# A change to a kernel

A Trainium2 kernel in raw Bass. Each change is traced through the code before it is run; then its result is given, and at the end why.

## The inputs

From the reference program:

~~~python
D_MODEL = 1024
BATCH = 1
SEQ = 512
DEPTH = 1
GRID_W = 64
CTX_LEN = 256
N_MIXERS = 4
EPS = 1e-6
N_MOD = 6
FNET_GROUPS = 4
FNET_GROUP_DIM = D_MODEL // FNET_GROUPS
NA_HEADS = 16
NA_HEAD_DIM = D_MODEL // NA_HEADS
NA_WIN_ROWS = 8
NA_WIN_COLS = 16
SG_CHUNK = 128
SG_GROUPS = 4
SG_DIM = D_MODEL
SG_GROUP_DIM = SG_DIM // SG_GROUPS
ATT_HEADS = 16
ATT_KV_HEADS = 4
ATT_GROUP = ATT_HEADS // ATT_KV_HEADS
ATT_HEAD_DIM = D_MODEL // ATT_HEADS
ATT_Q_BLOCK = 128
ROPE_THETA = 10000.0
FFN_DIM = 2816
FFN_CONV = 3
MIX_WIDTH = D_MODEL
RWKV_WIDTH = MIX_WIDTH // 2
POOL_WIDTH = MIX_WIDTH - RWKV_WIDTH
HEAD_SIZE = 64
N_HEADS = RWKV_WIDTH // HEAD_SIZE
D_DECAY_LORA = max(32, int(round(1.8 * RWKV_WIDTH ** 0.5 / 32)) * 32)
D_AAA_LORA = max(32, int(round(1.8 * RWKV_WIDTH ** 0.5 / 32)) * 32)
D_GATE_LORA = max(32, int(round(0.6 * RWKV_WIDTH ** 0.8 / 32)) * 32)
POOL_WINDOWS = (2, 4, 8, 16)
N_POOL_GROUPS = len(POOL_WINDOWS)
RWKV_COLS = sum(SPLIT_SIZES[:6])
def setup_inputs(seed=0):
    out = dict(first_inputs(seed))
    for name, value in second_inputs(seed + 1).items():
        if name != "x":
            out[name + "_2"] = value
    return out
def setup_inputs(seed=0):
    import zlib
    import numpy as np
    out = dict(_drawn_inputs(seed))
    spreads = {}
    factors = {'b_mod': 4.217,
     'g_norm_mix': 8.0,
     'g_norm_ffn': 7.515,
     'b_ffn_conv': 38.191,
     'w_lora_up_2': 7.835,
     'a0_2': 4.908,
     'ln_b_2': 8.0,
     'k_k_2': 3.08}
    for name, (base, spread) in spreads.items():
        noise = np.random.default_rng([zlib.crc32(name.encode()), seed]).standard_normal(out[name].shape)
        drawn = base * np.exp(spread * noise) if base else spread * noise
        out[name] = jnp.asarray(drawn.astype(out[name].dtype))
    for name, factor in factors.items():
        out[name] = (out[name] * factor).astype(out[name].dtype)
    return out
~~~

## The kernel

This version passes the check below. Parts that the changes do not touch are left out, as marked.

~~~python
from contextlib import ExitStack
import numpy as np
import concourse.bass as bass
from concourse import mybir
P = 128
T = 512
D = 1024
KT = D // P
F = 2816
FT = F // P
TT_ = T // P
FG = 256
# ... lines 13 to 17 left out
PAIRS = RW // P
CH = 64
NCH = T // CH
NCP = NCH // 2
# ... lines 22 to 28 left out
SB = 32
NSYS = 2 * NCP
# ... lines 31 to 33 left out
IN_STARTS = [IN_FIRST[name] + P * p for name, p in IN_ORDER]
# ... lines 35 to 43 left out
U_IN = U_DN1 + FT
U_OUT = U_IN + len(IN_STARTS)
U_UP2 = U_OUT + KT
# ... lines 47 to 49 left out
AHEAD = 3
# ... lines 51 to 88 left out
        self.bank, self.AA, self.MBR, self.MK, self.BT, self.KT, self.VT = bank, AA, MBR, MK, BT, KT, VT
        self.GH, self.MT, self.TT, self.X, self.S, self.RP, self.OV = GH, MT, TT, X, S, RP, OV
# ... lines 91 to 100 left out
def systems_of(tile, pair):
    half = tile[:, pair // 2 * 2 * NSYS:(pair // 2 + 1) * 2 * NSYS, :].rearrange("q (h p c) t -> q p h c t", h=2, p=2)
# ... lines 103 to 124 left out
def build(nc, a_vec, a_const, a_mask, a_x, a_xt, a_cs, a_wmod, a_w, a_lora, a_pool, out):
# ... lines 126 to 128 left out
    MUL, ADD, SUB, MAX = ALU.mult, ALU.add, ALU.subtract, ALU.max
    with ExitStack() as ctx:
# ... lines 131 to 215 left out
        norms = fresh("norms", [P, PAIRS, NSYS])
# ... lines 217 to 221 left out
        tri_g = view("tri_g", [P, PAIRS * NSYS, SB], o_hid + 42 * t4)
        tri_t = view("tri_t", [P, PAIRS * NSYS, SB], o_hid + 42 * t4)
        tri_m = view("tri_m", [P, SB, SB], o_hid + 32 * t4)
        tri_x = view("tri_x", [P, SB, SB], o_hid + 34 * t4)
        tri_p = view("tri_p", [P, SB * SB // 4], o_tb)
        off = view("off", [P, PAIRS * NSYS, SB], o_acc)
        def half_set(n, **places):
            def w(name, shape):
                return view(f"{name}{n}", shape, places[name])
            return Buffers(
                bank=4 * n, AA=w("AA", [P, NCP, 2, P]), MBR=w("MBR", [P, NCP, 2, P]), MK=w("MK", [P, 2, NCP, 2, P]),
                BT=w("BT", [P, T]), KT=w("KT", [P, T]), VT=w("VT", [P, T]), GH=w("GH", [P, 2, NSYS, HS]),
                MT=w("MT", [P, NCH, P]), TT=w("TT", [P, NSYS, P]), X=w("X", [P, NSYS, P]), S=w("S", [P, NCH, P]),
# ... lines 235 to 241 left out
        ps = ctx.enter_context(nc.psum_tensor("ps", [P, 8, T], f32))
        sems = {}
        def sem(name):
            if name not in sems:
                sems[name] = ctx.enter_context(nc.semaphore(name))
            return sems[name]
# ... lines 248 to 271 left out
        def _(sp):
# ... lines 273 to 333 left out
            load_through(U_UP0 + 20, U_IN + 6)
            sp.wait_ge(sem("stat"), turn_of("f1"))
            sp.dma_start(sumsq[:, 0:NMASK], a_mask[:, P:P + NMASK]).then_inc(sem("loaded_masks"), 16)
            load_through(U_IN + 6, NU)
# ... lines 338 to 343 left out
        def _(pool):
            def low(u, slot):
                pool.wait_ge(hi_done, u + 1)
                for q in range(LOW_PARTS):
                    c = slice(q * D // LOW_PARTS, (q + 1) * D // LOW_PARTS)
                    ins = nc.gpsimd.tensor_tensor(w_lo[:, slot, c], raw[:, slot, c], w_hi[:, slot, c].bitcast(f32), SUB)
                    ins.then_inc(lo_done if q == LOW_PARTS - 1 else sem("lo_part"), 1)
            def low_through(first, last):
                n = first
                while n % RING and n < last:
                    low(n, n % RING)
                    n += 1
                turns = (last - n) // RING
                if turns > 1:
                    with pool.Fori(0, turns) as i:
                        for j in range(RING):
                            low(i * RING + (n + j), j)
                    n += turns * RING
                while n < last:
                    low(n, n % RING)
                    n += 1
# ... lines 365 to 369 left out
                        pool.wait_ge(s["nx_sum"], m - 1)
                    nc.gpsimd.tensor_tensor(sumsq[:, :], sq_buf[:, 0, :] if m == 1 else sumsq[:, :], sq_buf[:, m, :], ADD).then_inc(s["nx_sum"], 1)
            low_through(0, U_UP1 + AHEAD - 1)
            sum_squares(0)
            low_through(U_UP1 + AHEAD - 1, U_IN + AHEAD - 1)
            sum_squares(1)
            low_through(U_IN + AHEAD - 1, U_IN + 11)
            u_next = U_OUT
            def pooling(g, win):
                def step(ins):
                    n_chain[0] += 1
                    ins.then_inc(sem("pool_chain"), 1)
                    pool.wait_ge(sem("pool_chain"), n_chain[0])
                x = pooled[:, g, :]
                pool.wait_ge(sem("in_read"), IN_ORDER.index(("pool", g)) + 1)
                step(nc.gpsimd.tensor_tensor(pool_b[:, PADW:PADW + 1], x[:, 0:1], ones[:, 0:1], MUL))
                step(nc.gpsimd.tensor_tensor(pool_b[:, PADW + 1:], x[:, 1:T], x[:, 0:T - 1], ADD))
                src, k = pool_b, 2
                while k < win:
                    dst = pool_b if src is not pool_b else pool_c
                    step(nc.gpsimd.tensor_tensor(dst[:, PADW:], src[:, PADW:], src[:, PADW - k:PADW + T - k], ADD))
                    src, k = dst, 2 * k
                inv = inv_count[:, g * PADW:(g + 1) * PADW]
                step(nc.gpsimd.tensor_tensor(src[:, PADW:2 * PADW], src[:, PADW:2 * PADW], inv, MUL))
                step(nc.gpsimd.tensor_tensor(src[:, 2 * PADW:], src[:, 2 * PADW:], inv[:, PADW - 1:PADW].to_broadcast([P, T - PADW]), MUL))
                nc.gpsimd.tensor_tensor(x, src[:, PADW:], x, SUB).then_inc(sem("pooled"), 1)
                pool.wait_ge(sem("pooled"), g + 1)
            n_chain = [0]
            def cleared(t):
                nc.gpsimd.memset(t[:, :, :], 0.0).then_inc(sem("cleared"), 1)
            pool.wait_ge(sem("bc_mm"), PAIRS)
            n_chain[0] += 1
# ... lines 402 to 412 stand in the diff
            cleared(sets[0].TT)
            cleared(sets[0].X)
            cleared(sets[0].S)
            cleared(sets[1].X)
            pool.wait_ge(unit_used, U_OUT)
            cleared(sets[0].MT)
            cleared(sets[1].MT)
            n_step = [0, 0]
            def pair(p):
                pe_did, ve_did, ac_did, _ = step_waits(pool, p)
                b = sets[p % 2]
                def did(name, ins):
                    n_step[p % 2] += 1
                    assert at(PO_STEPS, p, name) == n_step[p % 2]
                    ins.then_inc(pool_step[p % 2], 1)
                yield
                yield
                yield
                if p >= 2:
                    pool.wait_ge(tensor_step[p % 2], at(PE_STEPS, p - 2, "Wb"))
                pool.wait_ge(sem("tri_read"), p // 2 + 1)
                pool.wait_ge(sem("cleared"), cleared_through("MT1") if p < 2 else len(CLEARS))
                if p == 1:
                    pool.wait_ge(pool_step[0], at(PO_STEPS, 0, "X"))
                if p >= 2:
                    pool.wait_ge(sem("pooled"), len(WINDOWS))
                if p == 3:
                    pool.wait_ge(pool_step[0], at(PO_STEPS, 2, "X"))
                for e in (0, 2):
                    r = slice(e * SB, (e + 1) * SB)
                    ins = nc.gpsimd.tensor_copy(b.X[r, :, (e + 1) * SB:(e + 2) * SB].rearrange("q (h c) t -> q h c t", h=2), systems_of(off, p)[r])
                    if e == 0:
                        ins.then_inc(sem("x_half"), 1)
                did("X", ins)
# ... lines 447 to 471 left out
            low_through(u_next, NU)
            f2 = ffn_sems(2)
            for h in range(2):
                x = slice(h * HALF, (h + 1) * HALF)
# ... lines 476 to 481 left out
        def _(act):
            def after(s, n):
                act.wait_ge(s, n)
            def high(u, slot, turn, first=False):
# ... lines 486 to 488 left out
                nc.scalar.activation(w_hi[:, slot, :], raw[:, slot, :], ACT.Copy).then_inc(hi_done, 1)
# ... lines 490 to 493 left out
            def chain(ins):
                n_chain[0] += 1
                ins.then_inc(a_chain, 1)
                act.wait_ge(a_chain, n_chain[0])
            after(sem("loaded_vec"), 16)
            nc.scalar.activation(c_silu, v("c", 0, KT), ACT.Silu).then_inc(sem("c_silu"), 1)
            for t in range(TT_):
                after(sem(f"loaded_x{t}"), 16)
                chain(nc.scalar.activation(junk[:, :], x_tok[:, t, :], ACT.Square, accum_out=x_ss[:, t:t + 1]))
            nc.scalar.activation(x_ss, x_ss, ACT.Sqrt, bias=v("eps"), scale=1.0 / D).then_inc(sem("x_sd"), 1)
            after(sem("loaded_cs"), 16)
            nc.scalar.activation(cs_hi, cs_raw[:, :, :].rearrange("p a b -> p (a b)"), ACT.Copy).then_inc(sem("cs_hi"), 1)
            after(sem("x_rstd"), 1)
            for t in range(TT_):
                nc.scalar.activation(xn_hi[:, t * D:(t + 1) * D], x_tok[:, t, :], ACT.Copy, scale=x_ss[:, t:t + 1]).then_inc(sem("xn_hi"), 1)
            after(sem("cs_lo"), 1)
            for m in range(KT):
                b = 2 * (m % 3)
                after(sem("seq_mm"), m + 1)
                nc.scalar.activation(y_raw[:, m, 0:NCOS], ps[:, b, 0:NCOS], ACT.Copy).then_inc(sem("y_raw"), 1)
                nc.scalar.activation(y_raw[:, m, NCOS:NF], ps[:, b + 1, 0:NSIN], ACT.Copy).then_inc(sem("y_raw"), 1)
            high_n(0)
            after(sem("dc"), 1)
            nc.scalar.activation(y_hi.rearrange("p (m f) -> p m f", f=NF)[:, :, 0], y_dc, ACT.Copy).then_inc(sem("dc_hi"), 1)
            for m in range(KT):
                nc.scalar.activation(y_hi[:, m * NF + 1:(m + 1) * NF], y_raw[:, m, 1:NF], ACT.Copy, scale=gain[:, m:m + 1]).then_inc(sem("y_hi"), 1)
            for t in range(KT):
                after(sem("chan_mm"), t + 1)
                nc.scalar.activation(q_buf[:, t % 2, :], ps[:, 2 * (t % 3) + 1, 0:NSIN], ACT.Copy).then_inc(sem("q_new"), 1)
                after(sem("f_new"), t + 1)
                nc.scalar.activation(act_hi[:, t, :], f_buf[:, t % 2, :], ACT.Copy).then_inc(sem("f_hi"), 1)
                if t % 2 == 1 and t < 2 * AHEAD:
                    high_n((t + 1) // 2)
            def squares(s_new, s_sq, m, dst, ready=None):
# ... lines 528 to 530 left out
                nc.scalar.activation(dst, xT[:, m, :], ACT.Square).then_inc(s_sq, 1)
# ... lines 532 to 543 left out
            for m in range(KT):
# ... lines 545 to 549 left out
                nc.scalar.activation(act_hi[:, m, :], a_buf[:, m % 2, :], ACT.Copy).then_inc(sem("a_hi"), 1)
            def ffn(stage, u_up, u_dn):
                s, done = ffn_sems(stage), stage * FT
                def up_pair(i, first):
                    for q in range(2):
                        j = 2 * i + q
                        for h in range(2):
                            off = u_up + 2 * q + h + AHEAD
                            high(4 * i + off, off % RING, i + off // RING)
# ... lines 559 to 566 left out
                        nc.scalar.activation(hid_hi[:, bass.ds(j * T, T)], g_buf[:, q, :], ACT.Copy).then_inc(s["hid_hi"], 1)
# ... lines 568 to 576 left out
            def next_input(s, m, g):
                after(s["x_new"], m + 1)
                nc.scalar.activation(act_hi[:, m, :], xT[:, m, :], ACT.Copy, scale=v(g, m)).then_inc(s["nx_hi"], 1)
                if m == KT - 1:
                    high_n(U_IN + AHEAD - 1)
# ... lines 582 to 586 left out
            for m in range(KT):
                after(s0["x_new"], m + 1)
                nc.scalar.activation(act_hi[:, m, :], xT[:, m, :], ACT.Copy, scale=g_both[:, m:m + 1]).then_inc(s0["nx_hi"], 1)
# ... lines 590 to 594 left out
            after(sem("mid_ms"), 1)
            nc.scalar.activation(rstd[:, :], rstd[:, :], ACT.Sqrt).then_inc(sem("sd"), 1)
            ffn(1, U_UP1, U_DN1)
            s1 = ffn_sems(1)
            for m in range(KT):
                next_input(s1, m, "g_in")
            root("f1")
            def own_share(name, p, dst):
                i = IN_SHIFTED.index((name, p))
                after(sem("in_read"), IN_ORDER.index((name, p)) + 1)
                if name == "r" and p >= 2:
                    after(sem("r_used"), p - 1)
                if name == "v" and p >= 2:
                    after(sem("bc_mm"), p + 1)
                nc.scalar.activation(dst, pads[:, i % 2, 1:T + 1], ACT.Copy, scale=one_minus_mu[:, i:i + 1]).then_inc(sem("in_part"), 1)
            def in_new(name, p=0):
                after(sem("in_new"), IN_SHIFTED.index((name, p)) + 1)
            def decay_gates(p):
                b = 4 + 2 * (p % 2)
                after(sem("za_mm"), p + 1)
                nc.scalar.activation(rA[:, p, :], ps[:, b, :], ACT.Sigmoid, bias=v("w0", p))
                nc.scalar.activation(rB[:, p, :], ps[:, b + 1, :], ACT.Sigmoid, bias=v("a0", p)).then_inc(sem("za_read"), 1)
            def key_gain(p):
                after(sem("za_read"), p + 1)
                nc.scalar.activation(rBonus[:, p, :], rB[:, p, :], ACT.Identity, bias=one_minus_ka[:, p:p + 1], scale=v("k_a", p)).then_inc(sem("key_gain"), 1)
            def exponentials(p):
                after(sem("cs_ready"), p + 1)
                chain(nc.scalar.activation(pchunk[:, p, :], rR[:, p, CH - 1:T:CH], ACT.Exp, scale=-KAPPA))
                nc.scalar.activation(rK[:, p, :], rR[:, p, :], ACT.Exp, scale=KAPPA)
                nc.scalar.activation(rA[:, p, :], rA[:, p, :], ACT.Exp, scale=-KAPPA).then_inc(sem("exps"), 1)
                nc.scalar.activation(rR[:, p, :], rR[:, p, :], ACT.Exp, scale=-KAPPA).then_inc(sem("exps"), 1)
            def key_square(p):
# ... lines 627 to 633 stand in the diff
                nc.scalar.activation(sq[p].rearrange("q (s k) -> q s k", k=HS), norms[:, p, :].unsqueeze(2).to_broadcast([P, NSYS, HS]), ACT.Copy).then_inc(sem("nr_wide"), 1)
            def gate_out(p):
                after(sem("g_mm"), p + 1)
                nc.scalar.activation(rG[:, p, :], ps[:, 6 + p % 2, :], ACT.Copy).then_inc(sem("g_read"), 1)
            def tri_out(pp):
# ... lines 639 to 650 stand in the diff
                    high_n(U_IN + i + AHEAD)
                name, p = IN_ORDER[i]
                if i == 3:
                    decay_gates(0)
                    decay_gates(1)
                if i == 4:
                    decay_gates(2)
                    decay_gates(3)
                    exponentials(0)
                    exponentials(1)
                if i == 5:
                    gate_out(0)
                    gate_out(1)
                if i == 6:
                    gate_out(2)
                    gate_out(3)
                if i == 7:
                    key_norms()
                    for q in range(PAIRS):
# ... lines 670 to 675 stand in the diff
                if i == 0:
                    in_new("wa")
                    nc.scalar.activation(wa[0:32, 0, :], wa[0:32, 0, :], ACT.Tanh).then_inc(sem("wa_ready"), 1)
                if i == 1:
                    in_new("gx")
                    nc.scalar.activation(gx[:, 0, :], gx[:, 0, :], ACT.Sigmoid).then_inc(sem("g_in"), 1)
                if i == 3:
                    key_square(0)
                if i == 4:
                    key_square(1)
                    key_gain(0)
                    key_gain(1)
# ... lines 688 to 697 stand in the diff
                b = sets[p % 2]
                def did(name, ins):
                    n_step[p % 2] += 1
                    assert at(AC_STEPS, p, name) == n_step[p % 2], name
                    ins.then_inc(scalar_step[p % 2], 1)
                def copy(name, dst, bank, *pattern, **sizes):
                    pe_did(name)
                    src = ps[:, b.bank + bank, :]
                    did(name, nc.scalar.activation(dst, src.rearrange(*pattern, **sizes) if pattern else src, ACT.Copy))
                copy("tA", b.AA[:, :, :, 0:HS], 0, "q (c h k) -> q c h k", c=NCP, h=2)
                copy("tB", b.BT[:, :], 1)
                copy("tK", b.KT[:, :], 2)
                copy("tV", b.VT[:, :], 3)
                yield
                yield
                yield
                pe_did("AVa")
                did("AVa", nc.scalar.activation(b.AA[:, 0:2, :, HS:P], ps[:, b.bank + 2, 0:HALF].rearrange("q (c h k) -> q c h k", c=2, h=2), ACT.Copy))
                yield
                act.wait_ge(sem("tri_done"), 1)
                act.wait_ge(sem("cleared"), cleared_through(f"TT{p % 2}"))
                if p >= 2:
                    act.wait_ge(tensor_step[p % 2], at(PE_STEPS, p - 2, "GHb"))
                for e in range(4):
                    r = slice(e * SB, (e + 1) * SB)
                    ins = nc.scalar.activation(b.TT[r, :, e * SB:(e + 1) * SB].rearrange("q (h c) t -> q h c t", h=2), systems_of(tri_t, p)[r], ACT.Copy)
                did("TT", ins)
                copy("G1a", b.G1[:, 0:2, :, :], 0, "q (c h t) -> q c h t", c=2, h=2)
                yield
                copy("Wa", b.W[:, 0:2, :, :], 2, "q (c h t) -> q c h t", c=2, h=2)
                yield
                copy("GHa", b.GH[:, :, 0:4, :], 0, "q (s g k) -> q g s k", s=4, g=2)
# ... lines 730 to 740 left out
                did("sd", nc.scalar.activation(norms[:, p, :], ps[:, b.bank + 1, 0:NSYS], ACT.Sqrt, bias=v("gn_eps"), scale=1.0 / HS))
                yield
                ve_did("inv")
                did("wide", nc.scalar.activation(rK[:, p, :].rearrange("q (s k) -> q s k", k=HS), norms[:, p, :].unsqueeze(2).to_broadcast([P, NSYS, HS]), ACT.Copy))
                yield
                yield
            def mix_hi(p):
                nc.scalar.activation(act_hi[:, p, :], rG[:, p, :], ACT.Copy).then_inc(sem("mix_hi"), 1)
            def pool_hi(g):
                after(sem("pool_mm"), g + 1)
                nc.scalar.activation(act_hi[:, PAIRS + g, :], ps[:, g, :], ACT.Copy, scale=v("pool_scale", g)).then_inc(sem("pool_hi"), 1)
            def closing():
                assert U_OUT % RING == 3
                act.wait_ge(tensor_step[1], at(PE_STEPS, PAIRS - 1, "OV"))
                high_n(U_OUT)
# ... lines 756 to 760 left out
                high_n(U_OUT + 1)
# ... lines 762 to 764 left out
                high_n(U_OUT + 2)
# ... lines 766 to 774 left out
                high_n(U_OUT + RING - 1)
# ... lines 776 to 780 left out
            def x2_high(m):
                after(sem("act_free"), m + 1)
                after(sem("x2_new"), m + 1)
                nc.scalar.activation(act_hi[:, m, :], xT[:, m, :], ACT.Copy, scale=v("g_ffn2", m)).then_inc(sem("x2_hi"), 1)
            for m in range(KT - 1):
                if m:
                    high_n(U_OUT + m + AHEAD)
                x2_square(m)
            high_n(U_OUT + KT - 1 + AHEAD)
# ... lines 790 to 798 left out
            def y_widen(h):
                after(sem("y_inv"), h + 1)
                nc.scalar.activation(y_wide[:, h, :, :], norms[:, h, 0:2].unsqueeze(2).to_broadcast([P, 2, P]), ACT.Copy).then_inc(sem("y_wide"), 1)
            after(s2["silu"], 3 * FT)
            nc.scalar.activation(norms[:, 0, 0:1], v("eps"), ACT.Sqrt)
            for h in range(2):
                x = slice(h * HALF, (h + 1) * HALF)
# ... lines 806 to 814 left out
        def _(ve):
            after = ve.wait_ge
            count = {}
            def chain(ins, name=None):
                s = v_chain if name is None else sem(name)
                count[name] = count.get(name, 0) + 1
                ins.then_inc(s, 1)
                ve.wait_ge(s, count[name])
            def tt(o, a, b, op, name=None):
                chain(nc.vector.tensor_tensor(o, a, b, op), name)
            def stt(o, a, s, b, op0, op1, name=None):
                chain(nc.vector.scalar_tensor_tensor(o, a, s, b, op0, op1), name)
            def tsc(o, a, s1, s2, op0, op1, name=None):
                chain(nc.vector.tensor_scalar(o, a, s1, s2, op0, op1), name)
            after(sem("x_sd"), 1)
            chain(nc.vector.reciprocal(x_ss, x_ss), "x_rstd")
# ... lines 831 to 870 left out
            for t in range(KT):
# ... lines 872 to 875 left out
                chain(nc.vector.tensor_copy(f[:, NSIN:NSIN + 1], ps[:, b, NSIN:NSIN + 1]))
# ... lines 877 to 906 left out
            def inverse(which, name=None):
                after(sem("sd"), turn_of(which))
                chain(nc.vector.reciprocal(rstd[:, :], rstd[:, :]), name)
# ... lines 910 to 920 left out
            def ffn(stage, u_up):
# ... lines 922 to 955 left out
                if stage == 1:
                    ve.wait_ge(sem("sd"), turn_of("f0"))
                    chain(nc.vector.reciprocal(sumsq[:, :], sumsq[:, :]))
# ... lines 959 to 963 left out
            def next_x(stage, scale, g):
# ... lines 965 to 985 left out
                if stage == 0:
# ... lines 987 to 996 left out
                    chain(nc.vector.reciprocal(rstd[:, :], rstd[:, :]))
# ... lines 998 to 1005 left out
            chain(nc.vector.memset(pads[:, :, 0:1], 0.0))
            chain(nc.vector.memset(scan_mask[:, 0, :], 1.0))
            chain(nc.vector.memset(scan_mask[:, 0, 0:T:CH], 0.0))
            tsc(one_minus_ka, v("k_a", 0, PAIRS), -1.0, 1.0, MUL, ADD)
            tsc(one_minus_mu, v("mu", 0, NRW), -1.0, 1.0, MUL, ADD)
            def normed(name, p):
                i, u = IN_SHIFTED.index((name, p)), IN_ORDER.index((name, p))
                after(unit_used, U_IN + u + 1)
                tt(pads[:, i % 2, 1:T + 1], ps[:, u % 4, :], rstd[:, :], MUL, "in_read")
            def shifted(name, p, dst):
                i = IN_SHIFTED.index((name, p))
                after(sem("in_part"), i + 1)
                stt(dst, pads[:, i % 2, 0:T], v("mu", i), dst, MUL, ADD, "in_new")
            def decay(p):
                after(sem("za_read"), p + 1)
                chain(nc.vector.tensor_tensor_scan(rR[:, p, :], scan_mask[:, 0, :], rA[:, p, :], 0.0, MUL, ADD))
                tt(rA[:, p, :], rR[:, p, :], rA[:, p, :], SUB, "cs_ready")
            def key(p):
                after(sem("key_gain"), p + 1)
                tt(rBonus[:, p, :], rBonus[:, p, :], pk[p], MUL)
            def key_norms():
                after(sem("nr_ready"), 1)
                tsc(norms[:, :, :], norms[:, :, :], L2_EPS, None, MAX, ALU.bypass)
                chain(nc.vector.reciprocal(norms[:, :, :], norms[:, :, :]), "nr_inv")
            def raw_removal(p):
                after(sem("exps"), 2 * p + 2)
                stt(rB[:, p, :], pk[p], v("k_k", p), rB[:, p, :], MUL, MUL)
                tt(rB[:, p, :], rB[:, p, :], rK[:, p, :], MUL)
                stt(rA[:, p, :], pk[p], v("k_k", p), rA[:, p, :], MUL, MUL)
            def removal(p):
                after(sem("bc_mm"), p + 1)
                stt(rA[:, p, :], rA[:, p, :], -1.0, ps[:, 4 + p, :], MUL, MUL)
                tt(rB[:, p, :], rB[:, p, :], ps[:, 4 + p, :], MUL, "removed")
            def receptance(p):
                if p >= 2:
                    after(sem("bonus_mm"), p - 1)
                stt(rkt[:, p % 2, :], rt[:, p % 2, :], v("r_k", p), rBonus[:, p, :], MUL, MUL, "rk_ready")
                after(sem("exps"), 2 * p + 2)
                tt(rR[:, p, :], rt[:, p % 2, :], rR[:, p, :], MUL, "r_used")
            def bonus(p):
                after(sem("bonus_mm"), p + 1)
                after(sem("key_in"), p + 1)
                tt(rBonus[:, p, :], ps[:, 4 + p, :], rV[:, p, :], MUL, "prep")
            def pool_input(g):
# ... lines 1050 to 1057 stand in the diff
                yield
                for u in range(SB - 1):
                    n_t, n_s = SB - 1 - u, u + 1
                    prod = tri_p[:, 0:n_t * n_s].rearrange("p (t s) -> p t s", s=n_s)
                    tt(prod, tri_x[:, u:u + 1, 0:n_s].to_broadcast([P, n_t, n_s]), tri_m[:, u + 1:SB, u:u + 1].to_broadcast([P, n_t, n_s]), MUL)
                    rows = tri_x[:, u + 1:SB, 0:n_s]
                    tt(rows, rows, prod, ADD)
                    yield
                chain(nc.vector.transpose(tri_t[:, :, :].rearrange("p n t -> p t n"), tri_x[:, :, :]), "tri_done")
            solve = triangles()
            def solve_steps(n):
                for _ in range(n):
                    next(solve, None)
            for i, (name, p) in enumerate(IN_ORDER):
                if i == 3:
                    decay(0)
                    decay(1)
# ... lines 1075 to 1082 stand in the diff
                if name == "pool":
# ... lines 1084 to 1091 stand in the diff
                    raw_removal(0)
                    key(1)
# ... lines 1094 to 1125 stand in the diff
            def pair(p):
                pe_did, ve_did, ac_did, po_did = step_waits(ve, p)
                b = sets[p % 2]
                def did(name, ins):
                    n_step[p % 2] += 1
                    assert at(VE_STEPS, p, name) == n_step[p % 2], name
                    ins.then_inc(vector_step[p % 2], 1)
                def bank(k, n=1):
                    return ps[:, b.bank + k, :]
                yield
                for h, name in enumerate(("LRa", "LRb")):
                    pe_did("LR")
                    did(name, nc.vector.tensor_tensor(b.MBR[:, :, h, :], bank(h).rearrange("q (c t) -> q c t", t=P), mask_incl.unsqueeze(1).to_broadcast([P, NCP, P]), MUL))
                def keys(k, banks):
                    for h in range(2):
                        pe_did(f"K{k}")
                        did(f"K{k}{'ab'[h]}", nc.vector.tensor_tensor(
                            b.MK[:, ::-1, 2 * k:2 * k + 2, h, :].rearrange("q g c t -> q c g t"), bank(banks + h).rearrange("q (c g t) -> q c g t", c=2, g=2),
                            mask2.unsqueeze(1).to_broadcast([P, 2, 2, P]), MUL))
                keys(0, 2)
                yield
                keys(1, 0)
                yield
                pe_did("AVb")
                did("AVb", nc.vector.tensor_copy(b.AA[:, 2:4, :, HS:P], ps[:, b.bank + 3, 0:HALF].rearrange("q (c h k) -> q c h k", c=2, h=2)))
                yield
                pe_did("G1b")
                did("G1b", nc.vector.tensor_copy(b.G1[:, 2:4, :, :], bank(1).rearrange("q (c h t) -> q c h t", c=2, h=2)))
                yield
                pe_did("Wb")
                did("Wb", nc.vector.tensor_copy(b.W[:, 2:4, :, :], bank(3).rearrange("q (c h t) -> q c h t", c=2, h=2)))
                yield
# ... lines 1158 to 1163 left out
                heads = [(slice(h * HS, (h + 1) * HS)) for h in range(2)]
                for half, k, odd in (("a", 0, 0), ("b", 1, 1)):
                    pe_did(f"MT{half}")
                    after(sem("cleared"), cleared_through(f"MT{p % 2}"))
                    for r in heads:
                        ins = nc.vector.tensor_tensor(b.MT[r, odd:NCH:2, r], bank(k)[r, :].rearrange("q (c t) -> q c t", t=P)[:, :, r],
                                                      ident[r, r].unsqueeze(1).to_broadcast([HS, NCP, HS]), ADD)
                        if r is heads[0]:
                            ins.then_inc(sem("n_chain"), 1)
                    did(f"MT{half}", ins)
                for half, k, odd in (("a", 3, 0), ("b", 2, 1)):
                    pe_did(f"N{half}")
                    after(sem("cleared"), cleared_through(f"S{p % 2}"))
                    for r in heads:
                        ins = nc.vector.tensor_tensor(b.S[r, odd:NCH:2, r], bank(k)[r, :].rearrange("q (c t) -> q c t", t=P)[:, :, r],
                                                      pchunk[r, p, odd:NCH:2].unsqueeze(2).to_broadcast([HS, NCP, HS]), MUL)
                        if r is heads[0]:
                            ins.then_inc(sem("n_chain"), 1)
                    did(f"N{half}", ins)
# ... lines 1183 to 1191 left out
                chain(nc.vector.tensor_copy(y[:, 0:CH], b.OV[:, 0:CH]))
                did("Y", nc.vector.tensor_tensor(y[:, CH:T], bank(3)[:, CH:T], b.OV[:, CH:T], ADD))
# ... lines 1194 to 1230 left out
            def x2_new(m):
                after(unit_used, U_OUT + m + 1)
# ... lines 1233 to 1251 left out
            def x_out(h, m):
                x = slice(h * HALF, (h + 1) * HALF)
# ... lines 1254 to 1258 left out
            def y_tile(h, m):
                x = slice(h * HALF, (h + 1) * HALF)
# ... lines 1261 to 1280 left out
        def _(pe):
# ... lines 1282 to 1296 left out
            for m in range(KT):
# ... lines 1298 to 1300 left out
                for bank, c0, n in ((b, 0, NCOS), (b + 1, NCOS, NSIN)):
                    for k in range(TT_):
                        after(sem("xn_lo"), k + 1)
                        w = slice(k * D + m * P, k * D + (m + 1) * P)
                        x = slice(k * NF + c0, k * NF + c0 + n)
# ... lines 1306 to 1312 left out
            for t in range(KT):
# ... lines 1314 to 1318 left out
                for f, c0, n in ((0, 0, NCOS), (1, NCOS, NSIN)):
                    for kk in range(2):
                        x = slice((2 * g + kk) * NF + c0, (2 * g + kk) * NF + c0 + n)
# ... lines 1322 to 1343 left out
            def ffn(stage, u_up, u_dn, ready, mid):
                s, done = ffn_sems(stage), stage * FT
                def up_pair(i, first):
                    for q in range(2):
                        j = 2 * i + q
                        for h in range(2):
                            off = u_up + 2 * q + h
# ... lines 1351 to 1355 left out
                            unit_by_output(4 * i + off, off % RING, 2 * q + h, ready if first and q == 0 and h == 0 else None)
# ... lines 1357 to 1377 left out
                for kt in range(1, 4):
                    down(kt, u_dn + kt, (u_dn + kt) % RING, slice(kt * T, (kt + 1) * T), False, False)
# ... lines 1380 to 1383 left out
                if stage == 2:
                    for kt in range(4 * turns, FT - LAST_KT):
                        down(kt, u_dn + kt, (u_dn + kt) % RING, slice(kt * T, (kt + 1) * T), False, False)
# ... lines 1387 to 1390 left out
                for m in range(KT):
                    for kt in (FT - 2, FT - 1):
                        x = slice(kt * T, (kt + 1) * T)
# ... lines 1394 to 1397 left out
            def part(u, kt, m, h, stop):
                x = slice(kt * T + h * HALF, kt * T + (h + 1) * HALF)
# ... lines 1400 to 1427 left out
                after(s["x_new"], KT + 3)
                y_spread(1)
            def y_stat(parts):
                for t in range(2):
                    for i, sums in enumerate(parts):
                        last = nc.tensor.matmul(ps[:, 0, t:t + 1], sums[:, t * P:(t + 1) * P], ones[:, 0:1], start=i == 0, stop=i == len(parts) - 1)
                last.then_inc(sem("y_stat"), 1)
            def y_spread(h):
                after(sem("y_wide"), h + 1)
                for t in range(2):
                    last = nc.tensor.matmul(ps[:, 1 + h, t * P:(t + 1) * P], y_wide[:, h, t, :], ident, start=True, stop=True)
                last.then_inc(sem("y_bc"), 1)
            ffn(0, U_UP0, U_DN0, sem("a_lo"), lambda: mod_columns(GT2))
            s0, s1, s2 = (ffn_sems(i) for i in range(3))
            def mid_stats():
                after(s0["x_new"], KT)
                stat(s0["nx_sum"], KT - 1)
                stat(sem("mid_sum"), KT - 1, 7, mid_sq[:, :])
            ffn(1, U_UP1, U_DN1, s0["nx_lo"], mid_stats)
            def decay_product(p):
                b = 4 + 2 * (p % 2)
                cols = slice(p * P, (p + 1) * P)
                after(sem("wa_ready"), 1)
                after(sem("loaded_lora"), 48)
                if p >= 2:
                    after(sem("za_read"), p - 1)
                nc.tensor.matmul(ps[:, b, :], lora[:, 0, cols], wa[:, 0, :], start=True, stop=True)
                nc.tensor.matmul(ps[:, b + 1, :], lora[:, 1, cols], wa[:, 0, :], start=True, stop=True).then_inc(sem("za_mm"), 1)
            def gate_product(p):
                after(sem("g_in"), 1)
                after(sem("za_read"), PAIRS)
# ... lines 1459 to 1467 stand in the diff
                last.then_inc(sem("ss_mm"), 1)
            def key_scale(p):
                after(sem("nr_wide"), p + 1)
                if p >= 2:
                    after(sem("g_read"), p + 1)
                for t in range(TT_):
                    last = nc.tensor.matmul(ps[:, 4 + p, t * P:(t + 1) * P], sq[p][:, t * P:(t + 1) * P], ident, start=True, stop=True)
                last.then_inc(sem("bc_mm"), 1)
            def triangle_grams(p):
                b = 4 + 2 * (p // 2)
                after(sem("removed"), 2 * (p // 2) + 2)
                for c in range(NCP):
                    for odd in range(2):
                        for h in range(2):
                            r, cols = slice(h * HS, (h + 1) * HS), slice(c * P + odd * CH, c * P + (odd + 1) * CH)
                            o = (p % 2 * NCP + c) * CH
                            last = nc.tensor.matmul(ps[odd * CH:(odd + 1) * CH, b + h, o:o + CH], rB[r, p, cols], rA[r, p, cols], start=True, stop=True)
                last.then_inc(sem("tri_mm"), 1)
            def bonus_product(p):
                after(sem("rk_ready"), p + 1)
                after(sem("tri_read"), PAIRS // 2)
                nc.tensor.matmul(ps[:, 4 + p, :], bones, rkt[:, p % 2, :], start=True, stop=True).then_inc(sem("bonus_mm"), 1)
            def small_products(i):
                if i == 2:
                    decay_product(0)
                    decay_product(1)
                if i == 3:
                    decay_product(2)
                    decay_product(3)
                if i == 4:
                    gate_product(0)
                    gate_product(1)
# ... lines 1500 to 1507 stand in the diff
                if i == 8:
                    for p in range(PAIRS):
                        triangle_grams(p)
# ... lines 1511 to 1517 stand in the diff
                if i >= 4:
                    after(sem("in_read"), i - 3)
                unit_by_output(U_IN + i, (U_IN + i) % RING, i % 4, s1["nx_lo"] if i == 0 else None)
                if i == 0:
                    stat(s1["nx_sum"], KT - 1)
                small_products(i)
            after(sem("in_read"), len(IN_ORDER))
            n_step = [0, 0]
            def pair(p):
                _, ve_did, ac_did, po_did = step_waits(pe, p)
                b = sets[p % 2]
                def did(name, ins):
                    n_step[p % 2] += 1
                    assert at(PE_STEPS, p, name) == n_step[p % 2], name
                    ins.then_inc(tensor_step[p % 2], 1)
                def bank(k):
                    return ps[:, b.bank + k, :]
                for k, (name, src) in enumerate((("tA", rA), ("tB", rB), ("tK", rK), ("tV", rV))):
                    if p >= 2:
                        steps, names, read = ((vector_step, VE_STEPS, "yc"), (scalar_step, AC_STEPS, "sd"), (vector_step, VE_STEPS, "yn"), (vector_step, VE_STEPS, "Y"))[k]
                        pe.wait_ge(steps[p % 2], at(names, p - 2, read))
                    elif p == 1:
                        after(sem("prep"), k + 1)
                    if name == "tK":
                        after(sem("key_in"), p + 1)
                    for c in range(NCP):
                        cols = slice(c * P, (c + 1) * P)
                        last = nc.tensor.transpose(bank(k)[:, cols], src[:, p, cols], ident)
                    did(name, last)
                yield
                ac_did("tB")
                for c in range(NCP):
                    for h in range(2):
                        r, cols = slice(h * HS, (h + 1) * HS), slice(c * P, (c + 1) * P)
                        last = nc.tensor.matmul(bank(h)[:, cols], rB[r, p, cols], rR[r, p, cols], start=True, stop=True)
                did("LR", last)
                def keys(k, banks):
                    for c in (2 * k, 2 * k + 1):
                        for h in range(2):
                            r, cols = slice(h * HS, (h + 1) * HS), slice(c * P, (c + 1) * P)
# ... lines 1558 to 1575 left out
                def systems(half):
                    c0 = 0 if half == "a" else 2
                    return [(c, h, slice(((c - c0) * 2 + h) * P, ((c - c0) * 2 + h + 1) * P)) for c in (c0, c0 + 1) for h in range(2)]
# ... lines 1579 to 1601 left out
                for c in range(NCP):
                    for h in range(2):
                        r = slice(h * HS, (h + 1) * HS)
                        last = nc.tensor.matmul(ps[r, b.bank + 3, c * P:(c + 1) * P], b.GH[:, 0, 2 * c + h, :], b.MBR[:, c, h, :], start=True, stop=True)
                did("RP", last)
                for c in range(NCP):
                    for h in range(2):
                        r, o = slice(h * HS, (h + 1) * HS), slice(c * P, (c + 1) * P)
# ... lines 1610 to 1613 left out
                for half, k, odd in (("a", 0, 0), ("b", 1, 1)):
                    for c in range(odd, NCH, 2):
                        cp, r = c // 2, slice(odd * CH, (odd + 1) * CH)
                        last = nc.tensor.matmul(bank(k)[:, cp * P:(cp + 1) * P], b.GH[r, 0, 2 * cp:2 * cp + 2, :].rearrange("q s k -> q (s k)"), b.BT[r, cp * P:(cp + 1) * P], start=True, stop=True)
                    did(f"MT{half}", last)
                for half, k, odd in (("a", 3, 0), ("b", 2, 1)):
# ... lines 1620 to 1623 left out
                    for c in range(odd, NCH, 2):
                        cp, r = c // 2, slice(odd * CH, (odd + 1) * CH)
# ... lines 1626 to 1638 left out
                for c in range(1, NCH):
                    last = nc.tensor.matmul(bank(3)[:, c * CH:(c + 1) * CH], b.S[:, c - 1, :], b.RP[:, c * CH:(c + 1) * CH], start=True, stop=True)
# ... lines 1641 to 1656 left out
            def out_block(m, k, start, stop):
                u = U_OUT + m
# ... lines 1659 to 1697 left out
def _tables():
# ... lines 1699 to 1711 left out
    same = s // CH == t // CH
# ... lines 1713 to 1757 left out
~~~

## The check

Each version is built for the chip and then run in the instruction-level simulator with its race detector on. The run must end, and the outputs must be finite and agree with the reference within bounds. A version can fail by a data race, a semaphore race, a deadlock, NaN or inf, wrong values, a read of memory that it has not written, or a refusal by the build. The simulator fills memory that was never written with NaN and refuses most reads of bytes that still belong to an earlier tile. The race detector takes semaphore waits and drains, with what follows from them, as order. Queue order serves between TensorE's matmuls and transposes, except in the row-tile case below; on another engine it does not order a compute instruction's write after an earlier compute instruction's read, whatever the distance. It also counts as data races, when nothing orders them, two engines on one PSUM bank and 32-partition quadrant, reads included; two matmuls from different row tiles of one tiling mode into one bank and quadrant; and two Pool instructions in which different Q7 cores both read or both write the same 16 partitions, the cores being counted from each operand's start partition. A wait on an engine's compute instruction covers its earlier compute instructions. Most reads of SBUF or PSUM bytes last written under another tensor's name are refused, padding included.

## Change 1, to the kernel above

~~~diff
--- before.py
+++ after.py
@@ -402,11 +402,11 @@
             nc.gpsimd.memset(tri_x[:, :, :], 0.0).then_inc(sem("pool_chain"), 1)
             pool.wait_ge(sem("pool_chain"), n_chain[0])
             nc.gpsimd.memset(tri_x[:, :, :].rearrange("p t s -> p (t s)")[:, 0:SB * SB:SB + 1], 1.0).then_inc(sem("tri_unit"), 1)
-            low_through(U_IN + 11, U_IN + 14)
+            low_through(U_IN + 11, U_IN + 12)
             for p in range(PAIRS):
                 pool.wait_ge(sem("removed"), p + 1)
                 nc.gpsimd.tensor_tensor(rK[:, p, :], rBonus[:, p, :], rK[:, p, :], MUL).then_inc(sem("key_in"), 1)
-            low_through(U_IN + 14, U_OUT)
+            low_through(U_IN + 12, U_OUT)
             pool.wait_ge(sem("r_used"), PAIRS)
             pool.wait_ge(sem("in_new"), NRW)
             pool.wait_ge(sem("bonus_mm"), PAIRS)
@@ -627,7 +627,7 @@
                 in_new("k", p)
                 nc.scalar.activation(sq[p], pk[p], ACT.Square, scale=v("k_k", p)).then_inc(sem("sq_ready"), 1)
             def key_norms():
-                after(sem("ss_mm"), 1)
+                after(sem("ss_mm"), 2)
                 nc.scalar.activation(norms[:, :, :], ps[:, 4, 0:PAIRS * NSYS].rearrange("q (p s) -> q p s", s=NSYS), ACT.Sqrt).then_inc(sem("nr_ready"), 1)
             def widen(p):
                 after(sem("nr_inv"), 1)
@@ -639,12 +639,16 @@
                 after(sem("tri_mm"), 2 * pp + 2)
                 src = ps[:, 4 + 2 * pp:6 + 2 * pp, :].rearrange("q h (n t) -> q h n t", t=CH)
                 dst = slice(pp * 2 * NSYS, (pp + 1) * 2 * NSYS)
+                if pp == 0:
+                    for e in range(4):
+                        r = slice(e * SB, (e + 1) * SB)
+                        ins = nc.scalar.activation(tri_g[r, dst, :].rearrange("q (h n) t -> q h n t", h=2), src[r, :, :, e % 2 * SB:(e % 2 + 1) * SB], ACT.Copy)
+                    ins.then_inc(sem("tri_left"), 1)
+                else:
+                    after(sem("tri_right"), 4)
                 for e in (0, 2):
                     r = slice(e * SB, (e + 1) * SB)
-                    nc.scalar.activation(off[r, dst, :].rearrange("q (h n) t -> q h n t", h=2), src[r, :, :, SB:CH], ACT.Copy)
-                for e in range(4):
-                    r = slice(e * SB, (e + 1) * SB)
-                    ins = nc.scalar.activation(tri_g[r, dst, :].rearrange("q (h n) t -> q h n t", h=2), src[r, :, :, e % 2 * SB:(e % 2 + 1) * SB], ACT.Copy)
+                    ins = nc.scalar.activation(off[r, dst, :].rearrange("q (h n) t -> q h n t", h=2), src[r, :, :, SB:CH], ACT.Copy)
                 ins.then_inc(sem("tri_read"), 1)
             for i in range(len(IN_STARTS)):
                 if U_IN + i + AHEAD < U_OUT:
@@ -670,6 +674,7 @@
                         widen(q)
                 if i == 9:
                     tri_out(0)
+                if i == 10:
                     tri_out(1)
                 if name != "pool":
                     own_share(name, p, {"wa": wa[:, 0, :], "gx": gx[:, 0, :], "k": pk[p], "r": rt[:, p % 2, :], "v": rV[:, p, :]}[name])
@@ -688,10 +693,10 @@
                 if i == 5:
                     key_gain(2)
                     key_gain(3)
+                    key_square(2)
+                    key_square(3)
                     exponentials(2)
                     exponentials(3)
-                    key_square(2)
-                    key_square(3)
             n_step = [0, 0]
             def pair(p):
                 pe_did, ve_did, ac_did, po_did = step_waits(act, p)
@@ -1050,8 +1055,14 @@
                 i = IN_ORDER.index(("pool", g))
                 after(unit_used, U_IN + i + 1)
                 tt(pooled[:, g, :], ps[:, i % 4, :], rstd[:, :], MUL, "in_read")
+            def tri_right():
+                after(sem("tri_mm"), PAIRS)
+                src = ps[:, 6:8, :].rearrange("q h (n t) -> q h n t", t=CH)
+                for e in range(4):
+                    r = slice(e * SB, (e + 1) * SB)
+                    chain(nc.vector.tensor_copy(tri_g[r, 2 * NSYS:4 * NSYS, :].rearrange("q (h n) t -> q h n t", h=2), src[r, :, :, e % 2 * SB:(e % 2 + 1) * SB]), "tri_right")
             def triangles():
-                after(sem("tri_read"), PAIRS // 2)
+                after(sem("tri_left"), 1)
                 chain(nc.vector.transpose(tri_m[:, :, :], tri_g[:, :, :].rearrange("p n t -> p t n")))
                 after(sem("tri_unit"), 1)
                 after(sem("g_mm"), PAIRS)
@@ -1075,8 +1086,6 @@
                 if i == 4:
                     decay(2)
                     decay(3)
-                if i == 7:
-                    key_norms()
                 if i == 8:
                     for q in range(PAIRS):
                         removal(q)
@@ -1084,8 +1093,8 @@
                     pool_input(p)
                 else:
                     normed(name, p)
-                    if i == 11:
-                        receptance(1)
+                    if i >= 9:
+                        solve_steps(1)
                     shifted(name, p, {"wa": wa[:, 0, :], "gx": gx[:, 0, :], "k": pk[p], "r": rt[:, p % 2, :], "v": rV[:, p, :]}[name])
                 if i == 5:
                     key(0)
@@ -1094,32 +1103,31 @@
                     raw_removal(1)
                 if i == 6:
                     key(2)
+                    key_norms()
                     raw_removal(2)
                     key(3)
                 if i == 7:
                     raw_removal(3)
-                if i == 10:
+                if i == 8:
                     receptance(0)
-                    solve_steps(2)
-                if i == 11:
+                    tri_right()
+                if i == 9:
+                    solve_steps(1)
+                    receptance(1)
+                if i in (10, 11, 14, 15, 16):
                     solve_steps(4)
                 if i == 12:
-                    solve_steps(4)
                     receptance(2)
+                    solve_steps(2)
                 if i == 13:
-                    solve_steps(4)
                     receptance(3)
-                if i == 14:
-                    solve_steps(5)
-                if i == 15:
-                    solve_steps(6)
+                    solve_steps(2)
                 if i == 16:
-                    solve_steps(7)
                     bonus(0)
                     bonus(1)
-            solve_steps(SB)
             bonus(2)
             bonus(3)
+            solve_steps(SB)
             after(unit_used, U_OUT)
             after(sem("loaded_masks"), 16)
             n_step = [0, 0]
@@ -1459,9 +1467,9 @@
                 if p > 1:
                     after(sem("g_read"), p - 1)
                 nc.tensor.matmul(ps[:, 6 + p % 2, :], g_lora[:, p * P:(p + 1) * P], gx[:, 0, :], start=True, stop=True).then_inc(sem("g_mm"), 1)
-            def key_sums():
+            def key_sums(pp):
                 after(sem("za_read"), PAIRS - 1)
-                for p in range(PAIRS):
+                for p in (2 * pp, 2 * pp + 1):
                     after(sem("sq_ready"), p + 1)
                     for t in range(TT_):
                         last = nc.tensor.matmul(ps[:, 4, p * NSYS + 2 * t:p * NSYS + 2 * t + 2], sq[p][:, t * P:(t + 1) * P], bones[:, 0:P:HS], start=True, stop=True)
@@ -1500,8 +1508,9 @@
                 if i == 5:
                     gate_product(2)
                     gate_product(3)
+                    key_sums(0)
                 if i == 6:
-                    key_sums()
+                    key_sums(1)
                 if i == 7:
                     for p in range(PAIRS):
                         key_scale(p)
@@ -1511,7 +1520,7 @@
                 if i == 13:
                     bonus_product(0)
                     bonus_product(1)
-                if i == 15:
+                if i == 16:
                     bonus_product(2)
                     bonus_product(3)
             for i in range(len(IN_STARTS)):
~~~

### Trace

1. The diff, hunk by hunk.
- Pool: the first `low_through` now ends at `U_IN + 12`, so the `key_in` products come earlier.
- ACT `key_norms` waits `ss_mm` 2.
- ACT `tri_out(0)` copies `tri_g` left (rows 0:16) with new `tri_left`, then `off`. `tri_out(1)` waits new `tri_right` 4 and copies only `off`. `tri_out(1)` moves to i=10.
- ACT: `key_square(2)` and `(3)` go before `exponentials(2)`.
- VE: `tri_right()` copies banks 6 and 7 to `tri_g` rows 16:32, and `triangles` waits `tri_left`.
- VE: `key_norms`, `receptance`, solver steps and `bonus(2)`/`(3)` are re-placed.
- PE: `key_sums` is split over i=5 and i=6, and `bonus_product(2)`/`(3)` move to i=16.

2. Can Pool's earlier `key_in` block the weights? Unit `U_IN+11` is lowered first. Pool then waits `removed` 1..4, given by VE at the start of i=8, which waits `bc_mm` 4 from PE's i=7. None of these needs unit 12. Unit 12 follows, with ACT's `high_n(U_IN + i + AHEAD)` at i=9. The write of `rK[p]` follows `removed` p+1, by when VE's chained `raw_removal` reads of `rK` are finished; `rBonus` was written by `key(p)` at i=5 or i=6. No cycle and no unordered pair.

3. `key_sums`: is bank 4 free at PE i=5? Decay products 0 and 2 use banks 4 and 5; 1 and 3 use 6 and 7. `after(sem("za_read"), PAIRS - 1)` waits 3, so ACT has read bank 4 for p=2. `key_sums(0)` needs `sq_ready` 2 (ACT i=3 and 4); `key_sums(1)` needs 4 (ACT i=5). Columns are 0:16, then 16:32, each matmul single with `start=True`. The Trainium skill's PSUM page says such a matmul clears bits, not data, so the second batch leaves the first sums intact. `last.then_inc(sem("ss_mm"), 1)` stands outside the p loop, so two calls give 2, the number ACT waits for.

4. Does moving the squares disturb anything? `key_square(3)` waits `in_new` for k3, which VE gives at its `shifted` once ACT has issued that unit's `own_share`. That step waits for no exponential of pairs 2 or 3. `decay(2)` and `decay(3)` stand at VE i=4 ahead of that iteration's input, so the exponentials' `cs_ready` was no extra protection for k2 or k3. The placement of `sq` is left out, but its contents must live beside the exponentials until `key_scale`, in either order.

5. VE `key_norms` at the end of i=6 waits `nr_ready`, made at ACT i=7. ACT reaches i=7 after `own_share(6)` (if unit 6 is not pool), which needs VE's `normed(6)`, already issued. `gate_out(2)` and `(3)` need PE i=5, and `ss_mm` 2 needs PE i=6, which asks only `in_read` 3. ACT's `high_n(U_IN+10)` asks nothing VE withholds here. VE gets `nr_ready`, gives `nr_inv`, and ACT's `widen` proceeds. The next `raw_removal(2)` waits `exps` 6, issued at ACT i=5. It closes without a cycle.

6. The triangle evacuation. PE at i=8 writes grams 0 and 1 into banks 4 and 5, and 2 and 3 into 6 and 7. ACT `tri_out(0)` waits `tri_mm` 2 and reads 4 and 5. VE `tri_right` waits `tri_mm` 4 and reads 6 and 7. Do ACT and VE meet on a bank? `tri_out(1)` begins with `after(sem("tri_right"), 4)`, and the four chained copies raise exactly 4. The skill's PSUM page counts even two readers on one bank and quadrant as a collision; that wait separates them. `bonus_product` waits `tri_read` 2, which follows both ACT reads and, through ACT's wait, VE's reads.

7. Shapes and names. `src` is [128, 2, 8, 64], since 512/64 = 8. Each quadrant gives [32, 2, 8, 32]; the destination rows 16:32 split into h=2, n=8. One PSUM input and an fp32 SBUF output are legal on VE. VE and ACT write disjoint rows of `tri_g`, under that name. `triangles` transposes all 32 rows after `tri_left` 1 and after VE's own chained wait for 4. `tri_t` shares the bytes, but is written only at the solver's end, after the one `tri_g` read. Earlier contents of the region belonged to the hidden buffer, whose PE reads precede `tri_mm`.

8. What did the removed `tri_read` 2 protect in `triangles`? It covered the `tri_g` copies, now covered as above, and `off`, which the solver does not touch. Pool's read of `off` still waits `tri_read` p//2+1, raised after the `off` copies. `tri_unit` and `g_mm` 4 remain.

9. Is there a cycle at i=9? VE does `normed(9)`, then possibly the first solver step, waiting `tri_left`. ACT at i=9 runs `tri_out(0)` before `own_share(9)` and needs only PE i=8. `tri_unit` comes from Pool after unit `U_IN+10`, high at ACT i=7, and `bc_mm` 4. At i=10 ACT waits `tri_right`, done at VE i=8. All are earlier events.

10. `receptance(0)` and `(1)` now run at i=8 and i=9. Are r0 and r1 already shifted? `IN_ORDER` is left out. Old placements bound r1 to 10 or earlier; squares at 3 to 5 suggest k in 2..5. An order with r0 and r1 at 8 and 9, r2 and r3 at 12 and 13 fits every printed `receptance`, `r_used` and `bc_mm` wait. The printed lines neither show a violation nor fully exclude one. `rkt` is written after VE has waited `bc_mm` 4 and all earlier chained work.

11. `receptance(2)` at i=12 waits `bonus_mm` 1, from PE i=13, which needs `in_read` 10; VE has given 13. `receptance(3)` needs 2, from the same place. `bonus_product(2)` at PE i=16 needs `rk_ready` 3, raised at VE i=12. `bonus(2)` and `(3)` run after the loop with PE's products queued. Pool's `bonus_mm` 4 wait stands behind `low_through(..., U_OUT)`, so PE is not starved.

12. Solver count: 33 `next` calls finish it. The loop gives at most about 31, and the final `solve_steps(SB)` gives 32 more, with spare calls returning `None`. `tri_done` is reached before VE's pairs start.

13. The riskiest new access is VE reading banks 6 and 7 beside ACT; `after(sem("tri_right"), 4)` closes it. The remaining doubt is the hidden input order under the earlier `receptance`. No printed line gives a failure, so the forecast is a pass.

Verdict before the run: it passes the check (chance of passing: 82 in 100).

### Result

The version passed the check. It also gave the right result on a Trainium2 chip.

## Why change 1 passed

A near version failed with a data race:

~~~text
PsumBankConflict: PSUM bank conflict (core 0): DVE READ(ps) and the earlier Activation READ(ps) both use PSUM bank 6, partitions 0-31, and nothing orders them: the earlier instruction is Activation instruction #435 and engine DVE is only synchronized with Activation instructions through #427.
Prior Instruction I-1623 : ACT Activation wait:S[tri_mm]>=4 out=[dt.float32@off_118_set+512:[[1024, 32], [1, 512]]] in=[dt.float32@ps_set+3104:[[4096, 32], [64, 16], [1, 32]], 0, 1, 0] func=ActivationFunctionType.Copy 
[cut]
~~~

From that version to this one:

~~~diff
--- before.py
+++ after.py
@@ -645,4 +645,6 @@
                         ins = nc.scalar.activation(tri_g[r, dst, :].rearrange("q (h n) t -> q h n t", h=2), src[r, :, :, e % 2 * SB:(e % 2 + 1) * SB], ACT.Copy)
                     ins.then_inc(sem("tri_left"), 1)
+                else:
+                    after(sem("tri_right"), 4)
                 for e in (0, 2):
                     r = slice(e * SB, (e + 1) * SB)
@@ -673,4 +675,5 @@
                 if i == 9:
                     tri_out(0)
+                if i == 10:
                     tri_out(1)
                 if name != "pool":
@@ -1492,5 +1495,4 @@
                 after(sem("rk_ready"), p + 1)
                 after(sem("tri_read"), PAIRS // 2)
-                after(sem("tri_right"), 4)
                 nc.tensor.matmul(ps[:, 4 + p, :], bones, rkt[:, p % 2, :], start=True, stop=True).then_inc(sem("bonus_mm"), 1)
             def small_products(i):
~~~

The easiest place to break is the evacuation of banks 6 and 7. Both VE's `tri_right()` and ACT's `tri_out(1)` read them: VE takes the diagonal blocks into `tri_g`, ACT the `SB:CH` columns into `off`. `tri_mm` orders both after PE, not against each other.

The new `after(sem("tri_right"), 4)` closes this. The counter rises once per chained `tensor_copy`, four times in all, so ACT starts after VE's last read. The rule is in the check and in the skill's PSUM page: two engines on one bank and quadrant conflict, reads included.

The near version lacked the wait. Its message names a DVE read and an earlier Activation read of bank 6, partitions 0-31, the latter waiting only `S[tri_mm]>=4`. Offset 3104 is 6·512 + 32, bank 6 at column 32; its output `off` + 512 is row 16, so it is `tri_out(1)`'s first `off` copy.

The near version's `tri_right` wait stood on PE in `bonus_product`, which orders PE but not ACT. It can go, because `tri_read` 2 now follows `tri_right` 4. Before change 1 ACT made all these copies, so no second engine read the grams in these banks.

The trace in hindsight. The forecast was right. Step 6 decided it: four increments meet ACT's wait for 4, and the near version's message shows the conflict without it.

Step 5 is false at "asks only `in_read` 3": PE's i=6 also runs `key_sums(1)`, which waits `za_read` 3 and `sq_ready` up to 4. ACT's i=5 meets the latter, so no cycle follows.

Step 12's "at most about 31" rests on the left-out order. The fixed calls give 25, plus one for each non-pool unit from i=9; with the final 32 the 33 are reached anyway.

Steps 4 and 10 also guessed at `IN_ORDER` or the place of `sq`. The pass settles for the simulator the doubt about early `receptance`; the chip's result was also right.

To carry over. When part of a PSUM evacuation moves to a second engine, check for a wait between the two engines' reads of each bank and quadrant. A shared wait on the producing matmul, or a wait on PE with no later PE increment that the second reader waits for, does not order the two readers.
